# A change to a kernel

A Trainium2 kernel in Tile. Each change is traced through the code before it is run; then its result is given, and at the end why.

## The inputs

From the reference program:

~~~python
D_MODEL = 1024
BATCH = 1
SEQ = 512
DEPTH = 1
SSM_HEADS = 16
SSM_HEAD_DIM = 64
SSM_D_INNER = SSM_HEADS * SSM_HEAD_DIM
SSM_GROUPS = 2
SSM_STATE = 128
SSM_CONV_DIM = SSM_D_INNER + 2 * SSM_GROUPS * SSM_STATE
GDN_HEADS = 8
GDN_HEAD_K = 128
GDN_HEAD_V = 128
GDN_K_DIM = GDN_HEADS * GDN_HEAD_K
GDN_V_DIM = GDN_HEADS * GDN_HEAD_V
GDN_QKV_DIM = 2 * GDN_K_DIM + GDN_V_DIM
CONV_K = 4
CHUNK = 64
FFN_HIDDEN = -(-8 * D_MODEL // (3 * 256)) * 256
EPS = 1e-6
IN_SPLIT_SIZES = (SSM_D_INNER, SSM_CONV_DIM, SSM_HEADS,
                  GDN_QKV_DIM, GDN_V_DIM, GDN_HEADS, GDN_HEADS,
                  D_MODEL, D_MODEL)
IN_DIM = sum(IN_SPLIT_SIZES)
IN_SPLIT_IDX = tuple(int(i) for i in np.cumsum(IN_SPLIT_SIZES)[:-1])
_first_inputs = first_inputs
_narrow_inputs = first_inputs
HEAD_DIM = 64
RWKV_HEADS = 8
D_RWKV = RWKV_HEADS * HEAD_DIM
DECAY_LORA = 64
ICLR_LORA = 64
DECAY_SCALE = 0.606531
GN_EPS = 64e-5
ATT_HEADS = 8
D_ATT = ATT_HEADS * HEAD_DIM
def setup_inputs(seed=0):
    out = dict(first_inputs(seed))
    for name, value in second_inputs(seed + 1).items():
        if name != "x":
            out[name + "_2"] = value
    for name, value in third_inputs(seed + 2).items():
        if name != "x":
            out[name + "_3"] = value
    return out
def setup_inputs(seed=0):
    import zlib
    import numpy as np
    out = dict(_drawn_inputs(seed))
    spreads = {}
    factors = {'ssm_d': 3.338,
     'norm_w_2': 2.877,
     'w0_2': 3.382,
     'w_up_2': 3.684,
     'a0_2': 3.372,
     'a_up_2': 7.892,
     'k_k_2': 7.904,
     'r_k_2': 3.453,
     'gn_w_2': 6.388,
     'gn_b_2': 6.539,
     'q_gain_2': 8.0,
     'k_gain_2': 8.0,
     'w_b_out_2': 2.73,
     'ffn1_norm_3': 3.192,
     'mix_norm_3': 3.055,
     'a_ln_gain_3': 8.0,
     'a_ln_bias_3': 8.0,
     'a_b_s_3': 3.826,
     'b_q_norm_3': 6.55,
     'b_k_norm_3': 7.897,
     'b_lambda_q1_3': 64.0,
     'b_lambda_q2_3': 200.0,
     'b_lambda_k2_3': 8.0,
     'b_subln_3': 13.289,
     'ffn2_norm_3': 3.156}
    for name, (base, spread) in spreads.items():
        noise = np.random.default_rng([zlib.crc32(name.encode()), seed]).standard_normal(out[name].shape)
        drawn = base * np.exp(spread * noise) if base else spread * noise
        out[name] = __import__('jax').numpy.asarray(drawn.astype(out[name].dtype))
    for name, factor in factors.items():
        out[name] = (out[name] * factor).astype(out[name].dtype)
    return out
~~~

## The kernel

This version passes the check below. Parts that the changes do not touch are left out, as marked.

~~~python
import math
from contextlib import ExitStack, contextmanager
import numpy as np
import concourse.bacc as bacc
import concourse.bass as bass
import concourse.tile as tile
from concourse import mybir
from concourse.bass_utils import run_bass_kernel_spmd
F32 = mybir.dt.float32
FR = mybir.dt.float32r
BF = mybir.dt.bfloat16
I32 = mybir.dt.int32
I8 = mybir.dt.int8
AF = mybir.ActivationFunctionType
ALU = mybir.AluOpType
PSUM = bass.MemoryType.PSUM
P = 128
S = 512
D = 1024
NC4 = S // P
KB = D // P
FLT_MAX = 3.4028234e38
HALVES = slice(0, 64), slice(64, 128)
def dram_ap(ap, offset, pattern):
    return bass.AP(tensor=ap.tensor, offset=ap.offset + offset, ap=pattern)
class Env:
    def __init__(self, tc, ctx, n_long=33, n_tmp=6, n_scan=8, n_out=4):
        self.tc, self.nc = tc, tc.nc
        self.uid = 0
        pool = lambda name, **kw: ctx.enter_context(tc.tile_pool(name=name, **kw))
        self.cp = pool("consts", bufs=1)
        self.wp = pool("weights", bufs=2)
        self.gp = pool("general", bufs=1)
        self.sp = pool("small", bufs=1)
        self.lp = pool("linear", bufs=1, space=PSUM)
        self.ctx, self.pp = ctx, None
        self.banks()
        self.dp = pool("dram", bufs=1, space=bass.MemoryType.DRAM)
        self.bufs = dict(long=n_long, tmp=n_tmp, tmpa=n_scan, tmpb=n_scan, out=n_out)
        self.stream, self.bank = "", 0
    @contextmanager
    def on(self, stream):
        kept, self.stream = self.stream, stream
        yield
        self.stream = kept
    def name(self, base):
        self.uid += 1
        return f"{base}_{self.uid}"
    def const(self, shape, dt=F32, base="c"):
        n = self.name(base)
        return self.cp.tile(list(shape), dt, name=n, tag=n)
    def slot(self, tag, bufs, dt=F32, n=S):
        return self.gp.tile([P, n], dt, name=self.name(tag), tag=tag, bufs=bufs, padded_shape=None)
    def long(self, dt=F32):
        return self.slot("long", self.bufs["long"], dt)
    def out(self, dt=F32):
        return self.slot("out", self.bufs["out"], dt)
    def tmp(self, dt=F32):
        tag = "tmp" + self.stream
        return self.slot(tag, self.bufs[tag], dt)
    def small(self, n=64, dt=F32):
        size = 16 if n <= 16 else 64
        assert n <= size
        return self.sp.tile([P, n], dt, name=self.name("s"), tag=f"small{size}{self.stream}", bufs=12 if size == 16 else 2 if self.stream else 6)
    def junk(self):
        return self.sp.tile([P, P], BF, name=self.name("junk"), tag="junk" + self.stream, bufs=2)
    def ps_lin(self):
        return self.lp.tile([P, S], F32, name=self.name("pl"), tag="pl", bufs=2)
    def banks(self):
        if self.pp is not None:
            self.pool_stack.close()
        self.pool_stack = self.ctx.enter_context(ExitStack())
# ... lines 73 to 84 stand in the diff
    def setup_consts(self):
        nc = self.nc
        self.ident = self.const([P, P], base="ident")
        self.identb = self.const([P, P], BF, base="identb")
        self.ones = self.const([P, P], base="ones")
        self.upper = self.const([P, P], base="upper")
        self.slower = self.const([P, P], base="slower")
        self.supper = self.const([P, P], base="supper")
        self.negmask = self.const([P, P], BF, base="negmask")
        nc.vector.memset(self.ones, 1.0)
        tmpi = lambda: self.tmp(I32)[:, :P]
        row, col, xor, low = (tmpi() for _ in range(4))
        nc.gpsimd.iota(row, pattern=[[0, P]], base=0, channel_multiplier=1)
        nc.gpsimd.iota(col, pattern=[[1, P]], base=0, channel_multiplier=0)
        nc.vector.tensor_tensor(self.ident, row, col, ALU.is_equal)
        nc.vector.tensor_copy(self.identb, self.ident)
        nc.vector.tensor_tensor(self.upper, col, row, ALU.is_ge)
        nc.vector.tensor_tensor(self.slower, row, col, ALU.is_gt)
        nc.vector.tensor_tensor(self.supper, col, row, ALU.is_gt)
        nc.vector.tensor_scalar(self.negmask, self.slower, -1.0e30, None, op0=ALU.mult)
        nc.vector.tensor_tensor(xor, row, col, ALU.bitwise_xor)
        nc.vector.tensor_tensor(low, row, col, ALU.is_gt)
        self.mask = {}
        for lv in range(4, 6):
            eq = tmpi()
            nc.vector.tensor_scalar(eq, xor, lv, None, op0=ALU.logical_shift_right)
            m = self.const([P, P], I8, base="m")
            nc.vector.scalar_tensor_tensor(m, eq, 1.0, low, ALU.is_equal, ALU.mult)
            self.mask[lv] = m
        self.turn = 0
        self.dma = nc.scalar.dma_start
    def setup_blocks(self):
        nc = self.nc
        zero = self.tmp()
        nc.vector.memset(zero, 0.0)
        self.blocks = []
        for _ in range(4):
            n = self.name("blocks")
            d = self.dp.tile([4 * (P + 1), P], F32, name=n, tag=n)
            self.tc.keep_in_program_order(nc.sync.dma_start(dram_ap(d, 0, [[4 * P, P], [1, 4 * P]]), zero))
            nc.sync.dma_start(dram_ap(d, 4 * P * P, [[P, 4], [1, P]]), zero[0:4, 0:P])
            self.blocks.append(d)
    def columns(self, parts):
        nc = self.nc
        out, group, used = {}, [], 0
        def flush():
            rows = self.tmp()[:, :P]
            at = 0
            for _, ap, r in group:
                nc.gpsimd.dma_start(rows[at:at + r, :], ap)
                at += r
            ps = self.ps()
            nc.tensor.transpose(ps[:, :at], rows[:at, :], self.ident[:at, :at])
            cols = self.const([P, at], base="cols")
            nc.scalar.copy(cols, ps[:, :at])
            at = 0
            for name, _, r in group:
                out[name] = cols[:, at:at + r]
                at += r
        for name, ap in parts:
            r = ap.shape[0]
            if used + r > P:
                flush()
                group, used = [], 0
            group.append((name, ap, r))
            used += r
        flush()
        return out
    def bcast_load(self, ap1d, n):
        t = self.const([P, n], base="bc")
        self.nc.gpsimd.dma_start(t, dram_ap(ap1d, 0, [[0, P], [1, n]]))
        return t
    def rsqrt(self, ss, n, scale, eps):
        nc = self.nc
        v, y, t, h = (self.small(n) for _ in range(4))
        if isinstance(eps, float):
            nc.vector.tensor_scalar(v, ss, scale, eps, op0=ALU.mult, op1=ALU.add)
        else:
            nc.vector.scalar_tensor_tensor(v, ss, scale, eps, ALU.mult, ALU.add)
        nc.vector.tensor_scalar(t.bitcast(I32), v.bitcast(I32), 1, None, op0=ALU.logical_shift_right)
# ... lines 165 to 171 left out
    def split(self, src, hi, lo, pin=lambda ins: ins):
        pin(self.nc.scalar.copy(hi, src))
# ... lines 174 to 193 left out
        mm = self.nc.tensor.matmul
        mm(ps, wh, xh, start=first, stop=False)
        mm(ps, wh, xl, start=False, stop=False)
        mm(ps, wl, xh, start=False, stop=last)
# ... lines 198 to 208 left out
        mm = self.nc.tensor.matmul
# ... lines 210 to 226 left out
        ps = self.ps_lin()[0:hi.shape[2], :]
# ... lines 228 to 230 left out
    def to_tm(self, fm, r0, nf):
        ps = self.ps()
        v = ps[:, :NC4 * nf].rearrange("p (c f) -> p c f", c=NC4)
        rows = slice(r0, r0 + nf)
        for c in range(NC4):
            self.nc.tensor.transpose(v[:, c, :], fm[rows, c * P:(c + 1) * P], self.ident[rows, rows])
        return v
    def token_sums(self, acc):
        ps = self.ps()
# ... lines 240 to 244 left out
    def spread(self, r):
        ps = self.ps()
        for c in range(NC4):
            self.nc.tensor.transpose(ps[:, c * P:(c + 1) * P], r[:, c:c + 1].to_broadcast([P, P]), self.ident)
# ... lines 249 to 261 left out
    def norm(self, x, gain, tm=None, between={}):
# ... lines 263 to 265 left out
        def root(sums):
            nc.vector.tensor_copy(r, self.rsqrt(sums, NC4, 1.0 / D, 1e-6))
            ps = self.spread(r)
            rb = self.tmp()
            nc.scalar.copy(rb, ps)
# ... lines 271 to 273 left out
        for k in range(KB):
# ... lines 275 to 281 left out
            else:
                with self.on(("a", "b", "")[k % 3]):
                    src = self.ps()
                for c in range(NC4):
                    nc.tensor.transpose(src[:, c * P:(c + 1) * P], tm[k // 4][c][:, (k % 4) * P:(k % 4 + 1) * P], self.ident)
# ... lines 287 to 296 left out
            (nc.scalar.copy if k % 2 else nc.vector.tensor_copy)(x[k], src)
# ... lines 298 to 325 left out
    def pool_after(self, *tiles):
        t = self.small(16)[0:1, :]
        for i, x in enumerate(tiles):
            ins = self.nc.gpsimd.tensor_copy(t[:, i:i + 1], x[0:1, 0:1])
            if i:
                self.tc.keep_in_program_order(ins)
# ... lines 332 to 347 left out
    def store_tm(self, x, dst):
        nc = self.nc
        for c in range(NC4):
            for half in range(2):
                ps = self.ps()
                for j in range(4):
                    nc.tensor.transpose(ps[:, j * P:(j + 1) * P], x[half * 4 + j][:, c * P:(c + 1) * P], self.ident)
                t = self.tmp()
                (nc.scalar.copy if half else nc.vector.tensor_copy)(t, ps)
# ... lines 357 to 373 left out
    def tri_inv(self, at):
        nc = self.nc
        mm = nc.tensor.matmul
        H = lambda t, h: t[:, h * P:(h + 1) * P]
# ... lines 378 to 413 left out
        ps = self.ps()
        for h in range(4):
            nc.tensor.transpose(H(ps, h), H(z, h), self.ident)
        x = self.tmp()
        nc.scalar.copy(x, ps)
        half = lambda t: t.rearrange("p (h i) -> p h i", h=4)
        for lv in range(4, 7):
# ... lines 421 to 426 left out
            nc.scalar.copy(y, ps)
            ps = self.ps()[:, :256]
            if lv == 6:
                for h in range(4):
                    mm(half(ps)[0:64, h, :], half(y)[:, h, :], V(z)[:, h, 64:128], start=True, stop=True)
                nc.scalar.copy(V(z)[0:64, :, 64:128], half(ps)[0:64])
# ... lines 433 to 436 left out
            mask = left(self.mask[lv])[:, None, :, :].to_broadcast([P, 4, n, w])
# ... lines 438 to 440 left out
            for h in range(4):
                nc.tensor.transpose(H(ps, h), H(x, h), self.ident)
            z = self.tmp()
            nc.scalar.copy(z, ps)
def ffn(env, x, gain, wg, g0, wu, u0, wd, hidden, scale, aside=iter(())):
# ... lines 446 to 489 left out
        env.lin_fm(wd, 0, D, act, epi, k0=cuts[j], nk=cuts[j + 1] - cuts[j])
# ... lines 491 to 497 left out
def first_block(env, a, gain8, xtm, wraw, aside=iter(())):
    nc = env.nc
    mm = nc.tensor.matmul
# ... lines 501 to 515 left out
        which = env.const([P, n // 4], FR, base="which")
# ... lines 517 to 521 left out
    ps = env.ps()
    nc.tensor.transpose(ps[:, 0:8], gain8[0:8, :], env.ident[0:8, 0:8])
    gain = env.const([P, 8], base="gain")
    nc.scalar.copy(gain, ps[:, 0:8])
    x = []
    wparts = []
    def early_parts(i):
        return lambda: wparts.append(env.weights_parts(wraw[i], env.tc.keep_in_program_order))
# ... lines 530 to 559 left out
        nc.scalar.activation(e, ps, AF.Identity, scale=w[:, 3 * nt + i:3 * nt + i + 1], bias=bias)
# ... lines 561 to 573 left out
    nc.vector.tensor_tensor(dtv.rearrange("p (c h) -> p c h", c=4), dtp, s_dtb[:, None, :].to_broadcast([P, 4, 16]), ALU.add)
# ... lines 575 to 577 left out
    nc.vector.tensor_tensor(adt.rearrange("p (c h) -> p c h", c=4), dt.rearrange("p (c h) -> p c h", c=4),
                            s_nega[:, None, :].to_broadcast([P, 4, 16]), ALU.mult)
    def cums(src, n, base):
        ps = env.ps()
# ... lines 582 to 589 left out
    def sums_rows(src, n, which, base):
        two = env.tmp()[:, :2 * n]
        nc.vector.tensor_copy(two[:, 0:n], src)
        nc.scalar.copy(two[:, n:2 * n], src)
        ps = env.ps()[0:2 * n, 0:P]
        mm(ps, two, env.upper, start=True, stop=True)
        hi = env.tmp(FR)[0:2 * n, 0:P]
        nc.scalar.copy(hi, ps)
        lo = env.tmp()[0:2 * n, 0:P]
        nc.vector.tensor_tensor(lo, ps, hi.bitcast(F32), ALU.subtract)
        rows = env.const([P, S], FR, base=base + "rows")
        if 2 * n < P:
            nc.gpsimd.memset(rows[2 * n:].bitcast(F32), 0.0)
        for at, part in ((0, hi.bitcast(F32)), (n, lo)):
            r = slice(at, at + n)
            nc.vector.tensor_tensor(rows[r].rearrange("p (k i) -> p k i", k=4), part[r][:, None, :].to_broadcast([n, 4, P]),
                                    lane[r][:, :, None].to_broadcast([n, 4, P]), ALU.mult)
        return lambda col: (which[:, col // 4:col // 4 + 1].to_broadcast([P, P]), rows)
# ... lines 608 to 611 left out
    nc.vector.tensor_tensor(v3(gv), ab3[:, :, 0:8], g_dtb[:, None, :].to_broadcast([P, 4, 8]), ALU.add)
# ... lines 613 to 619 left out
    nc.vector.tensor_tensor(v3(gl), v3(gl), g_nega[:, None, :].to_broadcast([P, 4, 8]), ALU.mult)
# ... lines 621 to 628 left out
    env.lin_fm(w_in, XBC0, 256, raw, xbc_epi, ready=wparts[1:])
# ... lines 630 to 637 left out
    def decay_exp(sums, neg, cols4):
        ps = env.ps()
        v = ps.rearrange("p (h i) -> p h i", h=4)
        mm(v, env.identb, env.negmask[:, None, :].to_broadcast([P, 4, P]), start=True, stop=False)
        mm(ps, *sums(cols4[0]), start=False, stop=True)
        t = env.tmp()
        for k, col in enumerate(cols4):
            nc.scalar.activation(t[:, k * P:(k + 1) * P], v[:, k, :], AF.Exp, bias=neg[:, col:col + 1])
        return t
    h8 = lambda t: t.rearrange("p (h e) -> p h e", h=8)
    b64 = lambda t, c0: t[:, c0:c0 + 8][:, :, None].to_broadcast([P, 8, 64])
    st = [env.slot("state", 2) for _ in range(2)]
    def ssd_chunk(c):
        tok = slice(c * P, (c + 1) * P)
        xdt = []
        for g in range(2):
            ps = env.ps()
            for j in range(4):
                nc.tensor.transpose(ps[:, j * P:(j + 1) * P], xs[4 * g + j][:, tok], env.ident)
            t = env.tmp()
            nc.vector.tensor_tensor(h8(t), h8(ps), b64(dt, c * 16 + g * 8), ALU.mult)
            xdt.append(t)
        ps = env.ps()
        for g in range(2):
            nc.tensor.transpose(ps[:, g * P:(g + 1) * P], bm[g][:, tok], env.ident)
# ... lines 663 to 665 left out
        nc.scalar.copy(bt, ps)
        for g in range(2):
            ws = []
            for q in range(2):
                lt = decay_exp(s_sums, s_neg, [c * 16 + g * 8 + q * 4 + j for j in range(4)])
                gt = bt[:, (2 + g) * P:(3 + g) * P][:, None, :].to_broadcast([P, 4, P])
# ... lines 672 to 678 left out
            if c:
                po = env.ps()
                mm(po, cm[g][:, tok], st[g], start=True, stop=True)
                nc.vector.tensor_tensor(h8(y), h8(po), b64(s_ea, c * 16 + g * 8), ALU.mult)
                nc.vector.tensor_tensor(y, y, py, ALU.add)
            else:
                nc.scalar.copy(y, py)
            pt = env.ps()
            for j in range(4):
                nc.tensor.transpose(pt[:, j * P:(j + 1) * P], y[:, j * P:(j + 1) * P], env.ident)
            for j in range(4):
                xt = xs[4 * g + j][:, tok]
                nc.vector.scalar_tensor_tensor(xt, xt, skip[:, 4 * g + j:4 * g + j + 1], pt[:, j * P:(j + 1) * P], ALU.mult, ALU.add)
            if c < NC4 - 1:
                xd = env.tmp()
                nc.vector.tensor_tensor(h8(xd), h8(xdt[g]), b64(s_rev, c * 16 + g * 8), ALU.mult)
                pu = env.ps()
                mm(pu, bt[:, g * P:(g + 1) * P], xd, start=True, stop=True)
                if c:
                    nc.vector.tensor_tensor(h8(st[g]), h8(st[g]), b64(s_tot, c * 16 + g * 8), ALU.mult)
# ... lines 699 to 706 left out
    def gdn_half(b):
        state = env.slot("state", 2)
        H = lambda t, k: t[:, k * P:(k + 1) * P]
        h4 = lambda t: t.rearrange("p (h e) -> p h e", h=4)
        b128 = lambda t, c0: t[:, c0:c0 + 4][:, :, None].to_broadcast([P, 4, P])
        outs = []
        def chunk(c):
# ... lines 714 to 719 left out
            for k in range(4):
                nc.tensor.transpose(H(pk, k), qkv["k", 4 * b + k][:, tok], env.ident)
# ... lines 722 to 724 left out
            for k in range(4):
                nc.tensor.transpose(H(pq, k), qkv["q", 4 * b + k][:, tok], env.ident)
# ... lines 727 to 732 left out
            for k in range(4):
                nc.tensor.transpose(H(pv, k), qkv["v", 4 * b + k][:, tok], env.ident)
            vt = env.tmp()
            nc.scalar.copy(vt, pv)
            pf = env.ps()
            for k in range(4):
                nc.tensor.transpose(H(pf, k), H(kt, k), env.ident)
            kf = env.tmp()
            nc.scalar.copy(kf, pf)
# ... lines 742 to 756 left out
            if c:
# ... lines 758 to 767 left out
                nc.vector.tensor_tensor(vt, vt, pks, ALU.subtract)
            pu = env.ps()
            for k in range(4):
                mm(H(pu, k), H(z, k), H(vt, k), start=True, stop=True)
            nc.vector.tensor_tensor(h4(u), h4(pu), b128(beta, c0), ALU.mult)
            po = env.ps()
            for k in range(4):
                if c:
                    mm(H(po, k), H(eb, k), H(state, k), start=True, stop=False)
                mm(H(po, k), H(dec, k), H(u, k), start=not c, stop=True)
            if c < NC4 - 1:
# ... lines 779 to 784 left out
                else:
                    nc.scalar.copy(state, pst)
            so = env.small(16)
            junk = env.junk()
            for k in range(4):
                nc.scalar.activation(junk, H(po, k), AF.Square, accum_out=so[:, k:k + 1])
# ... lines 791 to 795 left out
            nc.vector.tensor_tensor(h4(o), h4(po), b128(r2, 0), ALU.mult)
# ... lines 797 to 801 left out
    def qkv_lin(b):
        for n, nm in enumerate("qkv"):
# ... lines 804 to 809 left out
    sums = [None, None]
    def z_epi(k, ps):
        g = k // 4
        t = env.tmp()
        nc.scalar.activation(t, ps, AF.Tanh, scale=0.5)
# ... lines 815 to 818 left out
        if sums[g] is not None:
            nc.vector.tensor_tensor(sq, sq, sums[g], ALU.add)
        sums[g] = sq
        if k == 5:
            normed(0)
    def normed(g):
        rb = env.token_rstd(sums[g], 0.25 / 512, 1e-6)
# ... lines 826 to 847 left out
    def gz_epi(k, ps):
        t = env.tmp()
        nc.scalar.activation(t, ps, AF.Tanh, scale=0.5)
        nc.vector.scalar_tensor_tensor(t, t, 1.0, ps, ALU.add, ALU.mult)
        pt = env.ps()
        for c in range(NC4):
            nc.tensor.transpose(pt[:, c * P:(c + 1) * P], og[k // 4][c][:, (k % 4) * P:(k % 4 + 1) * P], env.ident)
        nc.vector.scalar_tensor_tensor(t, t, gdn_norm[:, 0:1], pt, ALU.mult, ALU.mult)
# ... lines 856 to 904 left out
def modulation(env, a):
    nc = env.nc
    mm = nc.tensor.matmul
# ... lines 908 to 928 left out
        ps = env.ps()
# ... lines 930 to 936 left out
    env.mod = cols, gain, mod[:, 0:8], gate
    env.shift2 = env.const([P, 16], FR, base="shift2")
    two = env.shift2.rearrange("p (k e) -> p k e", e=2)
    nc.scalar.copy(two[:, :, 0], mod[:, 0:8])
    nc.vector.tensor_tensor(two[:, :, 1], mod[:, 0:8], two[:, :, 0].bitcast(F32), ALU.subtract)
def second_block(env, a, x, final=None):
    nc = env.nc
    mm = nc.tensor.matmul
# ... lines 945 to 947 left out
    H = lambda t, k: t[:, k * P:(k + 1) * P]
# ... lines 949 to 978 left out
    nc.scalar.copy(rb, env.spread(r))
    iqt, early = [None] * 4, 3
    for i in range(early):
        wh, wl = env.weights(w_in, 0, KB, IQ0 + i * P, P)
        pb = env.ps()[:, 0:2]
        for k in range(KB):
            for n, part in enumerate((wh, wl)):
# ... lines 986 to 989 left out
        ps = env.ps_lin()
# ... lines 991 to 1010 left out
    def iq_epi(i, ps):
        iqt[early + i] = env.long()
        nc.scalar.copy(iqt[early + i], ps)
    iw = env.const([P, 32], base="iw")
    ikt = None
    def index_lin():
# ... lines 1017 to 1019 left out
        nc.scalar.copy(ikt[0:72, :], env.lin_small(env.weights_parts(env.weights_raw(w_in, 0, KB, [(IK0, 72)])), h))
# ... lines 1021 to 1027 left out
    def score():
        for b in range(1, NC4):
            n = (b + 1) * P
            acc = env.long()
            for hd in range(8):
                if hd % 4 == 0:
                    four = []
                    for j in range(2):
                        for stream, rows in zip("ab", HALVES):
                            with env.on(stream):
                                four.append(env.ps())
                            mm(four[-1][:, :n], iqt[hd // 2 + j][rows, b * P:(b + 1) * P], ikt[rows, :n], start=True, stop=True)
                ps = four[hd % 4]
                t = env.tmp()
                nc.scalar.activation(t[:, :n], ps[:, :n], AF.Relu, scale=0.125)
                w = iw[:, b * 8 + hd:b * 8 + hd + 1]
                if hd:
# ... lines 1045 to 1049 left out
    def select():
        for b in range(1, NC4):
            n, acc = (b + 1) * P, masks[b]
            m8 = env.small(8)
            for _ in range(16):
                nc.vector.max(out=m8, in_=acc[:, :n])
                nc.vector.match_replace(out=acc[:, :n], in_to_replace=m8, in_values=acc[:, :n], imm_value=NEG)
            nc.vector.tensor_scalar(acc[:, :n], acc[:, :n], -2.9e38, -1.0e30, op0=ALU.is_gt, op1=ALU.mult)
            nc.vector.memset(acc[0:64, n - 64:n], -1.0e30)
# ... lines 1059 to 1081 left out
    def shifted(ps, i, half=False):
        t = env.long()
        m = (muh[:, i - 13:i - 12], muh[:, i - 9:i - 8]) if half else (cols["mu"][:, i:i + 1], nmu[:, i:i + 1])
        nc.scalar.activation(t, ps, AF.Identity, scale=m[1])
# ... lines 1086 to 1100 left out
    H = lambda t, k: t[:, k * P:(k + 1) * P]
    B4 = lambda m: m[:, None, :].to_broadcast([P, 4, P])
# ... lines 1103 to 1105 left out
    def rwkv_half(b, streams):
        bonus = env.const([P, 16], base="bonus")
        def prepare(j):
# ... lines 1109 to 1111 left out
            env.side_by_side([(out, ups[rows, i * P:(i + 1) * P], wa[rows, :]) for out, rows in zip((ps, ps2), HALVES)])
# ... lines 1113 to 1128 left out
            for c in range(NC4):
                for n, src in enumerate((sq, f)):
# ... lines 1131 to 1136 left out
            nc.vector.tensor_copy(wide.rearrange("p (h e) -> p h e", h=8), rk[:, :, None].to_broadcast([P, 8, 64]))
            ps = env.ps()
            for c in range(NC4):
                nc.tensor.transpose(H(ps, c), H(wide, c), env.ident)
# ... lines 1141 to 1149 left out
            nc.vector.tensor_tensor(c4(L), c4(L), rho[:, 0:4][:, :, None].to_broadcast([P, 4, P]), ALU.subtract)
# ... lines 1151 to 1168 left out
    def rwkv_scan(b, pre):
# ... lines 1170 to 1172 left out
        ys, pairs = [], []
        def chunk(c):
            tok = slice(c * P, (c + 1) * P)
            def token_major(*srcs):
                ps = env.ps()
                for n, src in enumerate(srcs):
                    for j in range(2):
                        nc.tensor.transpose(H(ps, 2 * n + j), src[j][:, tok], env.ident)
                t = env.tmp()
                nc.scalar.copy(t[:, :2 * P * len(srcs)], ps[:, :2 * P * len(srcs)])
                return t[:, :2 * P], t[:, 2 * P:]
            vt, rhs = token_major(v)
            mats = []
            for right, mask in ((kt, mstr), (rt, minc)):
                two = [env.ps() for _ in range(2)]
                env.side_by_side([(H(two[e], 2 * m + j), left[j][rows, tok], right[j][rows, tok])
                                  for m, left in enumerate((bn, kd)) for j in range(2) for e, rows in enumerate(HALVES)])
# ... lines 1190 to 1200 left out
            for j in range(2):
                if c:
                    mm(H(ps, j), kt[j][:, tok], H(state, j), start=True, stop=False)
                for k in (2 * j, 2 * j + 1):
                    mm(V(ps, k), akv(k), V(vt, k), start=not c, stop=not c or k % 2 == 1)
# ... lines 1206 to 1213 left out
            for j in range(2):
                if c:
                    mm(H(py, j), rt[j][:, tok], H(state, j), start=True, stop=False)
                for k in (2 * j, 2 * j + 1):
                    mm(V(py, k), prk(k), V(vt, k), start=not c, stop=False)
                    mm(V(py, k), prb(k), V(u, k), start=False, stop=not c or k % 2 == 1)
            if c < NC4 - 1:
                bt, kdt = token_major(bn, kd)
                ps = env.ps()
                for j in range(2):
                    mm(H(ps, j), H(bt, j), H(u, j), start=True, stop=False)
                    mm(H(ps, j), H(kdt, j), H(vt, j), start=False, stop=True)
# ... lines 1226 to 1233 left out
            nc.scalar.copy(y, py[:, :2 * P])
            nc.vector.reduce_sum(st[:, 0:4], y4, axis=mybir.AxisListType.X)
            nc.vector.tensor_scalar(st[:, 0:4], st[:, 0:4], 1.0 / 64, None, op0=ALU.mult)
            nc.vector.tensor_tensor(y4, y4, st[:, 0:4][:, :, None].to_broadcast([P, 4, 64]), ALU.subtract)
# ... lines 1238 to 1241 left out
            if c % 2 == 0:
                pairs.append(env.out())
            yo = pairs[-1][:, (c % 2) * 2 * P:(c % 2 + 1) * 2 * P]
            yo4 = yo.rearrange("p (h e) -> p h e", h=4)
            nc.vector.tensor_tensor(yo4, y4, rs[:, :, None].to_broadcast([P, 4, 64]), ALU.mult)
            cut = slice(b * 2 * P, (b + 1) * 2 * P)
            nc.vector.tensor_tensor(yo, yo, gnw[:, cut], ALU.mult)
            for k in range(4):
                nc.vector.scalar_tensor_tensor(V(yo, k), V(vt, k), bonus[:, c * 4 + k:c * 4 + k + 1], V(yo, k), ALU.mult, ALU.add)
            ys.append(yo)
        for c in range(NC4):
            with env.on("ab"[c % 2]):
                chunk(c)
        return ys
    ya = ([], [])
    def rwkv_out(b, ys):
        for j in range(2):
            i = 2 * b + j
            ps = env.ps()
            for c in range(NC4):
                nc.tensor.transpose(ps[:, c * P:(c + 1) * P], ys[c][:, j * P:(j + 1) * P], env.ident)
            nc.vector.scalar_tensor_tensor(pa[13 + i], ps, cols["gn_b"][:, i:i + 1], pa[13 + i], ALU.add, ALU.mult)
            hi, lo = env.parts(pa[13 + i])
            ya[0].append(hi)
            ya[1].append(lo)
    def g_epi(i, ps):
        e = shifted(ps, 13 + i, half=True)
        t = env.tmp()
        nc.scalar.activation(t, e, AF.Tanh)
        nc.vector.scalar_tensor_tensor(e, t, 1.0, e, ALU.add, ALU.mult)
        pa[13 + i] = e
    h8 = lambda t: t.rearrange("p (h e) -> p h e", h=8)
    gains = env.const([P, 2], base="qkgain")
    for n, nm in enumerate(("q_gain_2", "k_gain_2")):
        for e in range(2):
            nc.gpsimd.dma_start(gains[e * 64:(e + 1) * 64, n:n + 1], dram_ap(a[nm], 0, [[1, 64], [1, 1]]))
    nc.vector.tensor_tensor(gains[:, 0:1], gains[:, 0:1], gains[:, 1:2], ALU.mult)
    qf, kf, vt = [None] * 4, [None] * 4, [None] * 4
    qs = env.const([P, 32], base="qs")
    def head_rstd(sq):
        ps = env.ps()
        for c in range(NC4):
            mm(ps[:, 2 * c:2 * c + 2], H(sq, c), bones[:, 0:128:64], start=True, stop=True)
        return env.rsqrt(ps[:, 0:8], 8, 1.0 / 64, 1e-6)
    def q_epi(i, ps):
        sq = env.long()
        nc.scalar.activation(sq, ps, AF.Square)
        qf[i] = env.long()
        nc.scalar.copy(qf[i], ps)
        r = head_rstd(sq)
        nc.vector.tensor_scalar(qs.rearrange("p (c h) -> p c h", c=4)[:, :, 2 * i:2 * i + 2], r.rearrange("p (c h) -> p c h", c=4), 0.125, None, op0=ALU.mult)
    def k_epi(i, ps):
        sq = env.long()
        nc.scalar.activation(sq, ps, AF.Square)
        kf[i] = env.long()
        nc.scalar.copy(kf[i], ps)
        r = head_rstd(sq)
        wide = env.long()
        nc.vector.tensor_copy(h8(wide), r[:, :, None].to_broadcast([P, 8, 64]))
        ps = env.ps()
        for c in range(NC4):
            nc.tensor.transpose(H(ps, c), H(wide, c), env.ident)
        nc.vector.scalar_tensor_tensor(kf[i], kf[i], gains[:, 0:1], ps, ALU.mult, ALU.mult)
    def v_epi(c, g, ps):
        if g == 0:
            vt[c] = env.long()
        nc.scalar.copy(vt[c][:, g * 256:(g + 1) * 256], ps)
    pre, ys = {}, {}
    def g_lin():
        env.lin_fm(w_in, G0, 512, h, g_epi)
    def q_lin():
        env.lin_fm(w_in, Q0, 512, h, q_epi)
    def k_lin():
        env.lin_fm(w_in, AK0, 512, h, k_epi)
    def v_lin():
        env.lin_tm(w_in, AV0, h, v_epi)
    def prep(b):
        pre[b] = rwkv_half(b, (("a", "b"), ("", ""))[b])
    def scan(b):
        ys[b] = rwkv_scan(b, pre[b])
    index_lin()
    fetch = leave()
    score()
    wa_lin()
    rkv_lin(0)
# ... lines 1327 to 1336 stand in the diff
    for b in range(2):
        rwkv_out(b, ys[b])
    def gb_epi(i, ps):
        t = env.tmp()
        nc.scalar.activation(t, ps, AF.Tanh, scale=0.5)
        gb = env.long()
        nc.vector.scalar_tensor_tensor(gb, t, 1.0, ps, ALU.add, ALU.mult)
# ... lines 1344 to 1350 stand in the diff
        po = env.ps()
        def scores(f):
            out = env.ps_pair()
            env.side_by_side([(ps[:, :n], qf[f][rows, b * P:(b + 1) * P], kf[f][rows, :n]) for ps, rows in zip(out, HALVES)])
            return out
        def head(hd, ps):
            t = env.tmp()
            mx = env.small(2)
            nc.vector.tensor_tensor_reduce(t[:, :n], ps[:, :n], masks[b][:, :n], 1.0, -3.0e38, ALU.add, ALU.max, mx[:, 0:1])
            sc_ = qs[:, b * 8 + hd:b * 8 + hd + 1]
            nc.vector.scalar_tensor_tensor(mx[:, 1:2], mx[:, 0:1], -1.0, sc_, ALU.mult, ALU.mult)
            nc.scalar.activation(t[:, :n], t[:, :n], AF.Exp, scale=sc_, bias=mx[:, 1:2], accum_out=sums[:, hd:hd + 1])
            with env.on(""):
                ps = env.ps()
            for s in range(b + 1):
# ... lines 1366 to 1383 stand in the diff
    env.banks()
    merged = [None] * 8
    def gated(gate0, wproj, y, first):
        for t0 in range(8):
            tg = []
            def gate_epi(i, ps):
                tg.append(env.tmp())
                nc.scalar.activation(tg[0], ps, AF.Tanh, scale=0.5)
            env.lin_fm(w_in, gate0 + t0 * P, P, h, gate_epi)
            def proj_epi(i, ps):
                if first:
                    merged[t0] = env.long()
                    nc.vector.scalar_tensor_tensor(merged[t0], tg[0], 1.0, ps, ALU.add, ALU.mult)
                else:
                    nc.vector.scalar_tensor_tensor(tg[0], tg[0], 1.0, ps, ALU.add, ALU.mult)
                    nc.vector.tensor_tensor(merged[t0], merged[t0], tg[0], ALU.add)
            env.lin_fm(wproj, t0 * P, P, y, proj_epi, nk=4)
    gated(GMA0, a["w_a_out_2"][0], ya, True)
# ... lines 1402 to 1411 stand in the diff
    gated(GMB0, a["w_b_out_2"][0], yb, False)
    ms = ([], [])
    for k in range(8):
        hi, lo = env.hl()
        env.split(merged[k], hi, lo)
        ms[0].append(hi)
        ms[1].append(lo)
    x = fetch()
    def out_epi(i, ps):
        nc.vector.scalar_tensor_tensor(x[i], ps, gate[:, i:i + 1], x[i], ALU.mult, ALU.add)
    env.lin_fm(a["w_o_2"][0], 0, 1024, ms, out_epi)
    return x
D_FF = 2816
ROPE_THETA = 500000.0
def rope_tables(env, positions):
    nc = env.nc
    pos_i = env.const([P, 4], I32, base="pos_i")
    nc.gpsimd.dma_start(pos_i[:, :, None], dram_ap(positions, 0, [[1, P], [P, 4], [1, 1]]))
    pos = env.small(4)
    nc.vector.tensor_copy(pos, pos_i)
    inv = np.float32(ROPE_THETA) ** (-np.arange(0, 16, 2, dtype=np.float32) / np.float32(16))
    ang = env.const([P, 32], base="ang")
    a3 = ang.rearrange("p (c j) -> p c j", c=4)
    for j in range(8):
        nc.vector.tensor_scalar(a3[:, :, j], pos, float(inv[j]), None, op0=ALU.mult)
    turns = env.small(32, I32)
    n = env.small(32)
    nc.vector.tensor_scalar(turns, ang, 1.0 / (2 * math.pi), None, op0=ALU.mult)
    nc.vector.tensor_copy(n, turns)
    c1 = 6.28125
    c2 = float(np.float32(int((2 * math.pi - c1) * 2 ** 20)) / np.float32(2 ** 20))
    c3 = 2 * math.pi - c1 - c2
    for c in (c1, c2, c3):
        nc.vector.scalar_tensor_tensor(ang, n, -c, ang, ALU.mult, ALU.add)
    for wrap, op in ((-1.0, ALU.is_gt), (1.0, ALU.is_lt)):
        over = env.small(32)
        nc.vector.tensor_scalar(over, ang, -wrap * math.pi, wrap * 2 * math.pi, op0=op, op1=ALU.mult)
        nc.vector.tensor_tensor(ang, ang, over, ALU.add)
    nc.vector.tensor_scalar(ang, ang, 3.1415925, -3.1415925, op0=ALU.min, op1=ALU.max)
    sin = env.const([P, 32], base="sin")
    cos = env.const([P, 32], base="cos")
    nc.scalar.activation(sin, ang, AF.Sin)
    nc.scalar.activation(cos, ang, AF.Abs)
    nc.vector.tensor_scalar(cos, cos, -1.0, 0.5 * math.pi, op0=ALU.mult, op1=ALU.add)
    nc.scalar.activation(cos, cos, AF.Sin)
    return cos, sin
def third_block(env, a, x):
    nc = env.nc
    mm = nc.tensor.matmul
    w_in = a["w_in_3"][0]
    GA0, GB0, U0, VG0, Q0, K0, V0 = 0, 1024, 2048, 2560, 3072, 4096, 5120
    LAM = 0.8 - 0.6 * math.exp(-0.3 * 0)
    vec = lambda n: a[n][0].rearrange("(k p) -> k p", p=P)
    cols = env.columns([
        ("ffn1", vec("ffn1_norm_3")),
        ("mix", vec("mix_norm_3")),
        ("ffn2", vec("ffn2_norm_3")),
        ("subln", vec("b_subln_3")),
    ])
    cos, sin = rope_tables(env, a["positions_3"])
    H = lambda t, k: t[:, k * P:(k + 1) * P]
    vecs = env.tmp()
    for i, n in enumerate(("b_lambda_q1_3", "b_lambda_k1_3", "b_lambda_q2_3", "b_lambda_k2_3")):
        nc.gpsimd.dma_start(vecs[:, i * 64:(i + 1) * 64], dram_ap(a[n], 0, [[0, P], [1, 64]]))
    lam = env.const([P, 4], base="lamv")
    prod = env.small(64)
    for i in range(2):
        nc.vector.tensor_tensor(prod, vecs[:, i * 128:i * 128 + 64], vecs[:, i * 128 + 64:i * 128 + 128], ALU.mult)
        nc.vector.reduce_sum(lam[:, i:i + 1], prod, axis=mybir.AxisListType.X)
    nc.scalar.activation(lam[:, 0:2], lam[:, 0:2], AF.Exp)
    nc.vector.tensor_tensor(lam[:, 2:3], lam[:, 0:1], lam[:, 1:2], ALU.subtract)
    nc.vector.tensor_scalar(lam[:, 2:3], lam[:, 2:3], LAM, None, op0=ALU.add)
    subln = env.const([P, 1], base="subln")
    nc.vector.tensor_scalar(subln, cols["subln"], 1.0 - LAM, None, op0=ALU.mult)
    def gmlp_consts():
        wt = env.long(), env.long()
        for i in range(2):
            with env.on("ab"[i]):
                ws = env.tmp()
            nc.sync.dma_start(ws.rearrange("p (g s) -> p g s", g=4), a["a_w_s_3"][0, 4 * i:4 * i + 4].rearrange("g t s -> t g s"))
            ps = env.ps()
            for g in range(4):
                nc.tensor.transpose(H(ps, g), H(ws, g), env.ident)
# ... lines 1495 to 1498 left out
            nc.vector.copy_predicated(w3, minc[:, None, :].to_broadcast([P, 4, P]), ps.rearrange("p (g t) -> p g t", g=4))
# ... lines 1500 to 1512 left out
    for n, nm in enumerate(("b_q_norm_3", "b_k_norm_3")):
# ... lines 1514 to 1518 left out
    h8 = lambda t: t.rearrange("p (h e) -> p h e", h=8)
    turns = []
    for n in range(2):
        rows = []
        for table, at in ((cos, 0), (sin, 8), (cos, 8), (sin, 0)):
            t = env.const([P, 32], base="turn")
            g = gains[:, n * 64 + at:n * 64 + at + 8][:, None, :].to_broadcast([P, 4, 8])
            nc.vector.tensor_tensor(t.rearrange("p (c j) -> p c j", c=4), table.rearrange("p (c j) -> p c j", c=4), g, ALU.mult)
            rows.append(t)
        turns.append(rows)
# ... lines 1529 to 1533 left out
    def qk_half(col0, which, early=False):
        tm = [None] * 4
        ss = env.small(32)
        def epi(c, g, ps):
# ... lines 1538 to 1542 left out
            else:
                nc.scalar.copy(t, ps)
# ... lines 1545 to 1549 left out
            c1, s2, c2, s1 = (v[:, c * 8:(c + 1) * 8][:, None, :].to_broadcast([P, 4, 8]) for v in turns[which])
# ... lines 1551 to 1561 left out
        for c in range(NC4):
            nc.vector.tensor_tensor(h8(tm[c]), h8(tm[c]), r[:, c * 8:(c + 1) * 8][:, :, None].to_broadcast([P, 8, 64]), ALU.mult)
        out = []
        for f in range(4):
            ps = env.ps()
            for c in range(NC4):
                nc.tensor.transpose(H(ps, c), H(tm[c], f), env.ident)
# ... lines 1569 to 1572 left out
    def safe_norm(o):
        h4 = lambda t: t.rearrange("p (h e) -> p h e", h=4)
        b4 = lambda t: t[:, :, None].to_broadcast([P, 4, P])
# ... lines 1576 to 1593 left out
    def attend(half, qf, kf, vt):
        outs = []
        def head(b, hd, o):
            n = (b + 1) * P
            st = env.small(8)
            two, ex = env.ps_pair(), []
            env.side_by_side([(ps[:, :n], qf[hd][rows, b * P:(b + 1) * P], kf[hd][rows, :n]) for ps, rows in zip(two, HALVES)])
            for m, ps in enumerate(two):
                t = env.tmp()
                nc.vector.tensor_tensor_reduce(t[:, :n], ps[:, :n], causal[:, S - n:], -1.0, 3.0e38, ALU.add, ALU.min, st[:, m:m + 1])
                nc.scalar.activation(t[:, :n], t[:, :n], AF.Exp, scale=-1.0, bias=st[:, m:m + 1], accum_out=st[:, 4 + m:5 + m])
                ex.append(t)
            nc.vector.reciprocal(st[:, 6:8], st[:, 4:6])
            nc.vector.tensor_tensor(st[:, 7:8], st[:, 7:8], lam[:, 2:3], ALU.mult)
            nc.scalar.activation(ex[1][:, :n], ex[1][:, :n], AF.Copy, scale=st[:, 7:8])
            nc.vector.scalar_tensor_tensor(ex[0][:, :n], ex[0][:, :n], st[:, 6:7], ex[1][:, :n], ALU.mult, ALU.subtract)
            with env.on(""):
                ps = env.ps()
            for s in range(b + 1):
                nc.tensor.transpose(H(ps, s), H(ex[0], s), env.ident)
            pt = env.tmp()
            nc.scalar.copy(pt[:, :n], ps[:, :n])
            with env.on(""):
                po = env.ps()
            for s in range(b + 1):
                mm(po[:, :P], H(pt, s), H(vt[s], hd), start=s == 0, stop=s == b)
            nc.scalar.copy(H(o, hd), po[:, :P])
        for b in range(NC4):
            o = env.out()
            for hd in range(4):
                with env.on("ab"[hd % 2]):
                    head(b, hd, o)
# ... lines 1626 to 1629 left out
    def finish(outs):
        for f in range(4):
            ps = env.ps()
            for c in range(NC4):
                nc.tensor.transpose(H(ps, c), H(outs[c], f), env.ident)
# ... lines 1635 to 1639 left out
    def v_half(half):
        vt = [None] * 4
        def epi(c, g, ps):
            if g == 0:
                vt[c] = env.long()
            nc.scalar.copy(vt[c][:, g * 256:(g + 1) * 256], ps)
        env.lin_tm(w_in, V0 + half * S, h, epi)
        return vt
    qf, kf, vt = qk_half(Q0, 0, True), qk_half(K0, 1), v_half(0)
    env.banks()
    o0 = attend(0, qf, kf, vt)
# ... lines 1651 to 1659 left out
    sums = env.const([P, 8], base="sums")
    def vg_epi(c, g, ps):
        if g == 0:
            vg[c] = env.long()
        nc.scalar.activation(vg[c][:, g * 256:(g + 1) * 256], ps, AF.Gelu, accum_out=sums[:, 2 * c + g:2 * c + g + 1])
# ... lines 1665 to 1668 left out
        nc.vector.tensor_tensor(st[:, 0:1], sums[:, 2 * c:2 * c + 1], sums[:, 2 * c + 1:2 * c + 2], ALU.add)
# ... lines 1670 to 1678 left out
    for pair in range(4):
        ps = env.ps()
# ... lines 1681 to 1686 left out
        nc.vector.tensor_tensor(c4(t), c4(ps), H(bs, pair)[:, None, :].to_broadcast([P, 4, P]), ALU.add)
# ... lines 1688 to 1708 left out
    qf, kf, vt = qk_half(Q0 + S, 0), qk_half(K0 + S, 1), v_half(1)
    env.banks()
    o1 = attend(1, qf, kf, vt)
# ... lines 1712 to 1727 left out
def kernel(**inputs):
# ... lines 1729 to 1735 left out
    with tile.TileContext(nc) as tc:
        with ExitStack() as ctx:
            env = Env(tc, ctx, n_long=32)
            with tc.high_priority():
# ... lines 1740 to 1751 left out
~~~

## The check

Each version is built for the chip and then run in the instruction-level simulator with its race detector on. The run must end, and the outputs must be finite and agree with the reference within bounds. A version can fail by a data race, a semaphore race, a deadlock, NaN or inf, wrong values, a read of memory that it has not written, or a refusal by the build. The simulator fills memory that was never written with NaN and refuses most reads of bytes that still belong to an earlier tile. Tile gives a tile its slot at its first write; tiles of one tag take their slots in the order in which the code first writes them, while other ready work may be reordered; a deadlock over slots is found when the kernel is built.

## Change 1, to the kernel above

~~~diff
--- before.py
+++ after.py
@@ -73,12 +73,16 @@
         self.pp = self.pool_stack.enter_context(self.tc.tile_pool(name=self.name("psum"), bufs=1, space=PSUM, reuse_waits="tile"))
     def ps(self):
         return self.pp.tile([P, S], F32, name=self.name("pa"), tag="pa" + self.stream, bufs=2)
-    def side_by_side(self, calls):
+    def side_by_side(self, calls, steps=1):
         mm = self.nc.tensor.matmul
-        mm(*calls[0], start=True, stop=True)
-        for c in calls[1:]:
-            with self.tc.high_priority():
-                self.tc.keep_in_program_order(mm(*c, start=True, stop=True))
+        each = len(calls) // steps
+        for i, c in enumerate(calls):
+            flags = dict(start=i < each, stop=i >= len(calls) - each)
+            if i:
+                with self.tc.high_priority():
+                    self.tc.keep_in_program_order(mm(*c, **flags))
+            else:
+                mm(*c, **flags)
     def ps_pair(self):
         t = self.pp.tile([P, 2 * S], F32, name=self.name("pq"), tag="pq", bufs=2)
         return t[:, 0:S], t[:, S:2 * S]
@@ -1327,10 +1331,10 @@
     prep(0)
     scan(0)
     rkv_lin(1)
+    select()
     g_lin()
     prep(1)
     scan(1)
-    select()
     q_lin()
     k_lin()
     v_lin()
@@ -1344,7 +1348,7 @@
         nc.vector.tensor_scalar(gb, gb, 0.5, None, op0=ALU.mult)
         gbt.append(gb)
     gbt = []
-    otm = []
+    ofm = []
     def attend(b):
         n = (b + 1) * P
         sums = env.small(16)
@@ -1366,18 +1370,24 @@
                 nc.tensor.transpose(H(ps, s), H(t, s), env.ident)
             pt = env.tmp()
             nc.scalar.copy(pt[:, :n], ps[:, :n])
-            for s in range(b + 1):
-                mm(po[:, hd * 64:(hd + 1) * 64], H(pt, s), vt[s][:, hd * 64:(hd + 1) * 64], start=s == 0, stop=s == b)
+            return pt
         for q in range(2):
             pairs = [scores(2 * q + j) for j in range(2)]
             for j in range(2):
+                f, pts = 2 * q + j, []
                 for e in range(2):
                     with env.on("ab"[e]):
-                        head(4 * q + 2 * j + e, pairs[j][e])
+                        pts.append(head(2 * f + e, pairs[j][e]))
+                env.side_by_side([(H(po, f)[rows, :], vt[s][:, (2 * f + e) * 64:(2 * f + e + 1) * 64], H(pts[e], s))
+                                  for s in range(b + 1) for e, rows in enumerate(HALVES)], b + 1)
         nc.vector.reciprocal(sums[:, 8:16], sums[:, 0:8])
+        ps = env.ps()
+        for f in range(4):
+            nc.tensor.transpose(H(ps, f), sums[:, 8 + 2 * f:10 + 2 * f][:, :, None].to_broadcast([P, 2, 64]), env.ident)
         o = env.out()
-        nc.vector.tensor_tensor(h8(o), h8(po), sums[:, 8:16][:, :, None].to_broadcast([P, 8, 64]), ALU.mult)
-        otm.append(o)
+        nc.scalar.copy(o, ps)
+        nc.vector.tensor_tensor(o, o, po, ALU.mult)
+        ofm.append(o)
     env.banks()
     for b in range(NC4):
         attend(b)
@@ -1402,10 +1412,8 @@
     env.lin_fm(w_in, GB0, 512, h, gb_epi)
     yb = ([], [])
     for f in range(4):
-        ps = env.ps()
         for c in range(NC4):
-            nc.tensor.transpose(H(ps, c), otm[c][:, f * P:(f + 1) * P], env.ident)
-        nc.vector.tensor_tensor(gbt[f], gbt[f], ps, ALU.mult)
+            nc.vector.tensor_tensor(H(gbt[f], c), H(gbt[f], c), H(ofm[c], f), ALU.mult)
         hi, lo = env.parts(gbt[f])
         yb[0].append(hi)
         yb[1].append(lo)
~~~

### Trace

1. The hunks, in order.
 - `side_by_side`: gains `steps`. `start`/`stop` now depend on the index; calls from the second on stay pinned and high-priority.
 - Schedule: `select()` moves from after `scan(1)` to before `g_lin()`. It touches `masks` and the small tag.
 - `otm` becomes `ofm`, a list of `out` tiles.
 - `attend`: the value matmuls leave `head` and run per pair into `H(po, f)[rows, :]` (tag `pa`). A second `pa` tile takes four transposes of broadcast reciprocals. `o` is filled by ScalarE and multiplied by `po`.
 - Tail: the per-`f` transposes and their `pa` tile go. VectorE multiplies `gbt[f]` by blocks of `ofm[c]`.

2. Do the old callers keep their flags? With `steps=1`, `each = len(calls)`. Every `i` satisfies `i < each`, and `i >= len(calls) - each` is `i >= 0`. All are start and stop, and call 0 is unpinned as before.

3. New caller flags. The list has `2*(b+1)` entries and `steps = b+1`, so `each = 2`.
 - b=0: two calls, both start and stop.
 - b=1: calls 0,1 (s=0, e=0,1) start, calls 2,3 (s=1) stop.
 - b=3: eight calls; 0,1 start, 2..5 neither, 6,7 stop.
 
 The comprehension puts `s` outside and `e` inside, so the two starters are exactly the first matmul of each half.

4. Does the second starter destroy the first half's accumulation? Both write the same bank and the same columns `f*128..f*128+127`. Half e=0 writes partitions 0..63 (quadrants 0,1), half e=1 writes 64..127 (quadrants 2,3). The Trainium skill's PSUM page says `first_mm` clears the bank only in the quadrants written, and that groups in different quadrants are independent. Neither half clears the other's bits.

5. Does the start of f=1 clear the bits of f=0 while that group is open? It does clear them in the same bank and quadrants. In code order the f=0 group has its stop calls before f=1's first call. That first call is unpinned, so order must come from elsewhere: Tile tracks dependencies at bank level inside a tensor and gives two TensorE instructions on one bank queue order, and matmuls complete in program order. The group of f=0 is finished before the clear, and cleared bits leave its data intact.

6. Can two matmuls side by side in one bank collide? Each contracts over 128 partitions of `vt[s]` and of `pts[e]`, so both span all row tiles and differ only in column position, 0 and 64. The same page quotes that different column tiles may access one bank at the same time on disjoint partitions; the forbidden case is different row tiles. The output starts 0 and 64 are legal column positions. M=64 and N=128, so each output is 512 bytes in a partition of one bank. There is no collision.

7. Operands and values. `vt[s][:, (2*f+e)*64 : +64]` is [128 keys, 64 features] in SBUF. `H(pts[e], s)` is [128 keys, 128 queries], since `pt` holds the transposed exponentials. The result is [64 features, 128 queries] = sum over keys of v times p. Head index: `head(2*f+e, pairs[j][e])` with `f = 2*q+j` equals the old `4*q+2*j+e`. For f=3, e=1 it is head 7, columns 448..511. `pts[e]` is written for columns up to `n = (b+1)*128`, and s runs to b, so nothing unwritten is read.

8. Slots of tag `pa` (2). After `env.banks()` the uses are `pl` 2 banks, `pa` 2, and `pq` 2 tiles of 2 banks: 8 in total.
 - First writes are now: `ps` of head 0, `ps` of head 1, then `po`. The two `ps` tiles may fill both slots; each is freed by `nc.scalar.copy(pt[:, :n], ps[:, :n])`, which does not depend on `po`. `po` then takes one.
 - Heads 2..7 pass through the other slot.
 - The last `ps = env.ps()` takes the other slot after head 7's copy and needs no third.
 - Its release is `nc.scalar.copy(o, ps)`; `po` is released by the multiply. The next `attend` follows with no cycle.

9. Does the pinned, high-priority matmul block its own producers? Its inputs are both `pt` copies, whose transposes stand before the group in the code. The scores of q=1 need `pq` slots freed by `tensor_tensor_reduce` of q=0, also earlier. In tags `tmpa` and `tmpb` (8 slots each) one pair holds one `t` and one `pt` per stream. Following code order always makes progress.

10. The reciprocals. `nc.vector.reciprocal(sums[:, 8:16], sums[:, 0:8])` writes before the transposes read. For f, `sums[:, 8+2f:10+2f]` broadcast to [P,2,64] has 128 free elements: 64 of head 2f, then 64 of head 2f+1. Its transpose puts head 2f on partitions 0..63 and 2f+1 on 64..127, matching step 7.
 - Is the three-dimensional input legal? The printed transposes take two-dimensional inputs; `spread` passes a zero-step broadcast `r[:, c:c+1].to_broadcast([P, P])`. An operand pattern can carry several element dimensions, per the Trainium skill's SBUF page, and dim 0 remains the partition. The hardware form therefore fits. Whether the builder compares shapes by rank cannot be read from the printed lines; this stays the main residue.
 - Four transposes each clear the bank's bits, but none accumulates, so all 512 columns survive.

11. Final combine in `attend`. `nc.scalar.copy(o, ps)` fills all of `o`. `nc.vector.tensor_tensor(o, o, po, ALU.mult)` has one PSUM input and one SBUF input, within VectorE's limit. `po` is fully written: 4 blocks of 128 columns times both halves. ScalarE reads the `ps` bank, VectorE reads the `po` bank, and those are different tiles, hence different banks.

12. Tail. `ofm[c]` holds at column block f the features f*128..+127 of query block c. `gbt[f]` is feature-major with tokens along the free axis, so `H(gbt[f], c) * H(ofm[c], f)` is the same element as the old transpose gave. Writes are in place with identical access patterns. Four `out` tiles are live at once, for 4 slots. Those of the scans were last read by `rwkv_out`, which stands before the first `attend`, so the first writes can proceed.

13. The moved `select()`. It reads `masks` from `score()`, which runs before `wa_lin()`, and needs nothing from `g_lin`, `prep(1)` or `scan(1)` in its printed lines. `m8` takes a 16-wide small slot and dies after the loop. Its readers in `attend` come later either way. The lines after 1058 are left out; an extra `long` tile there would be held longer, which cannot be settled here. The printed mask tiles were already live across those phases.

14. Weighing. The riskiest new access is the pair of accumulation groups in one bank with two starters. It closes on `start=i < each` with `each = 2` and on the quadrants of `HALVES`. Layout, head order, slots and bank counts agree. What remains is the acceptance of the three-dimensional transpose input and the lines left out after 1058, neither with printed evidence of a fault. The forecast is that the version passes, with a build refusal as the next likeliest outcome.

Verdict before the run: it passes the check (chance of passing: 80 in 100).

### Result

The version was refused by the build.

~~~text
AssertionError: matmul: the stationary operand (lhsT) lowers to [[16, 128], [1, 2], [0, 64]], which must be a [K, M] pattern with exactly one free dimension (got 3 dims including the partition dim); slice or rearrange lhsT so its free dims merge (the compiler back end: "RHS AP can only have one free dimension")
  line 1755, in kernel: x = second_block(env, a, x, final)
  line 1393, in second_block: attend(b)
  line 1386, in attend: nc.tensor.transpose(H(ps, f), sums[:, 8 + 2 * f:10 + 2 * f][:, :, None].to_broadcast([P, 2, 64]), env.ident)
~~~

## Trying a fix

The build refuses a stationary operand with two free dimensions. In `attend`, `sums[:, 8 + 2 * f:10 + 2 * f][:, :, None].to_broadcast([P, 2, 64])` lowers to 128 partitions at row step 16, then `[1, 2]` for the two heads and `[0, 64]` for the repetition. Steps 1 and 0 cannot merge into one dimension. The added transpose line set this off; step 10 named the risk but judged that the form fits. `spread` repeats a single column, so its pattern has only one free dimension. A repair can lay the eight repeated reciprocals out in SBUF before transposing 128-column blocks, as `k_epi` does with `wide`. The tile `o` can hold them, since `nc.scalar.copy(o, ps)` overwrites it only after the transposes have read it. No other printed transpose has this slip.

~~~diff
--- before.py
+++ after.py
@@ -1382,8 +1382,9 @@
                                   for s in range(b + 1) for e, rows in enumerate(HALVES)], b + 1)
         nc.vector.reciprocal(sums[:, 8:16], sums[:, 0:8])
+        o = env.out()
+        nc.vector.tensor_copy(h8(o), sums[:, 8:16][:, :, None].to_broadcast([P, 8, 64]))
         ps = env.ps()
         for f in range(4):
-            nc.tensor.transpose(H(ps, f), sums[:, 8 + 2 * f:10 + 2 * f][:, :, None].to_broadcast([P, 2, 64]), env.ident)
-        o = env.out()
+            nc.tensor.transpose(H(ps, f), H(o, f), env.ident)
         nc.scalar.copy(o, ps)
         nc.vector.tensor_tensor(o, o, po, ALU.mult)
~~~

Each `H(o, f)` is a plain block of 128 adjacent columns, so the stationary pattern has one free dimension. Its transpose puts head `2 * f` on the lower 64 partitions and the next head above. No tile is added; `o` only takes its slot slightly earlier, with four live in four slots. The tracked read before the overwrite keeps the order. What may still show is a fault in the paired accumulations or the moved `select`, hidden by the refusal. Chance of passing: 82 in 100.

The patched version passed the check.

The run confirms that the plain blocks `H(o, f)` are accepted and that the paired accumulations and the moved `select()` pass together in the simulator; it tests none of these hunks alone, and the patched version was not run on a chip. The patch cures the fault for the check and keeps the whole change. It adds one VectorE copy per `attend(b)`, and `o` takes its slot before the transposes.

## Why change 1 failed

The data operand of a transpose is the stationary operand of a matmul, and the builder allows that operand exactly one free dimension. The rule comes from the message. Two free dimensions with counts above 1 merge only if the outer step equals the inner step times the inner count. Here that product is 0 * 64 = 0 while the outer step is 1.

Before the change the same kind of broadcast went only into VectorE's `tensor_tensor` in `attend`, and the transposes of `otm[c]` took plain 128-column slices.

On a chip. The build refuses this version, so no program exists and nothing reaches a chip.

The trace in hindsight. Step 10 went wrong. It picked out the operand and asked "Is the three-dimensional input legal?", then answered from the general fact that an operand pattern can carry several element dimensions. That was not checked for the stationary side of a matmul. It then called the builder's acceptance unreadable and left it as a residue, so step 14 forecast a pass.

The printed code gave a contrast. Where a multi-dimensional broadcast meets a matmul, in `decay_exp`, `env.negmask[:, None, :].to_broadcast([P, 4, P])` is the moving operand, while the stationary one is plain `env.identb`. Working out whether steps 1 and 0 merge would have shown that two free dimensions remain. Step 13's open question about `select` concerns lines that the patched version shares, and it passed.

To carry over. When a change feeds a broadcast or rearranged view to a transpose or, outside `perf_mode=DoubleRow` with its 3D pattern, as the stationary matmul operand, write out its [step, count] pairs and merge them; exactly one free dimension must remain. A multi-dimensional view that is accepted as the moving operand is no evidence for the stationary one.
